# A change to a kernel

A Trainium2 kernel in Tile for eight cores. Each change is traced through the code before it is run; then its result is given, and at the end why.

## The inputs

From the reference program:

~~~python
D_MODEL = 1024
BATCH = 1
SEQ = 512
DEPTH = 1
GRID_W = 64
CTX_LEN = 256
RET_HEADS = 4
RET_QK = 128
RET_V = 256
RET_CHUNK = 128
RET_ROPE_BASE = 10000.0
MLA_HEADS = 8
MLA_NOPE = 64
MLA_ROPE = 32
MLA_V = 64
MLA_Q_RANK = 384
MLA_KV_RANK = 256
ROPE_BASE = 10000.0
Q_BLOCK = 128
D_FF = -(-8 * D_MODEL // (3 * 256)) * 256
IN_SPLITS = (RET_HEADS * RET_QK, RET_HEADS * RET_QK, RET_HEADS * RET_V, RET_HEADS * RET_V,
             MLA_Q_RANK, MLA_KV_RANK, MLA_ROPE, D_MODEL, D_MODEL)
IN_WIDTH = sum(IN_SPLITS)
LN_EPS = 1e-5
RMS_EPS = 1e-6
kernel_name = 'hybrid_retention_mla_prefix_dit_block'
_drawn_inputs = setup_float32
def setup_float32(seed: int = 0) -> dict:
    key = jax.random.key(0)
    ks = jax.random.split(key, 22)
    f32 = jnp.float32
    beta = (8.0 * DEPTH) ** -0.25
    def nrm(k, shape, scale):
        return jax.random.normal(k, shape, f32) * scale
    dec0 = jnp.log(jnp.exp2(5.0 + jnp.arange(RET_HEADS, dtype=f32)) - 1.0)
    return {
        'x': nrm(ks[0], (BATCH, SEQ, D_MODEL), 1.0),
        'c': nrm(ks[1], (BATCH, D_MODEL), 1.0),
        'ctx': nrm(ks[2], (BATCH, CTX_LEN, D_MODEL), 1.0),
        'c_ctx': nrm(ks[3], (D_MODEL,), 1.0),
        'w_ada': nrm(ks[4], (DEPTH, D_MODEL, 6 * D_MODEL), D_MODEL ** -0.5),
        'b_ada': nrm(ks[5], (DEPTH, 6 * D_MODEL), 0.02),
        'w_in': nrm(ks[6], (DEPTH, D_MODEL, IN_WIDTH), D_MODEL ** -0.5),
        'ret_decay_f': dec0 + nrm(ks[7], (DEPTH, RET_HEADS), 0.1),
        'ret_decay_b': dec0 + nrm(ks[8], (DEPTH, RET_HEADS), 0.1),
        'w_ret_o': nrm(ks[9], (DEPTH, RET_HEADS * RET_V, D_MODEL), beta * (RET_HEADS * RET_V) ** -0.5),
        'mla_q_norm': 1.0 + nrm(ks[10], (DEPTH, MLA_Q_RANK), 0.02),
        'w_uq': nrm(ks[11], (DEPTH, MLA_Q_RANK, MLA_HEADS * (MLA_NOPE + MLA_ROPE)), MLA_Q_RANK ** -0.5),
        'mla_kv_norm': 1.0 + nrm(ks[12], (DEPTH, MLA_KV_RANK), 0.02),
        'w_ukv': nrm(ks[13], (DEPTH, MLA_KV_RANK, MLA_HEADS * (MLA_NOPE + MLA_V)), MLA_KV_RANK ** -0.5),
        'w_mla_o': nrm(ks[14], (DEPTH, MLA_HEADS * MLA_V, D_MODEL), beta * (MLA_HEADS * MLA_V) ** -0.5),
        'w_out': nrm(ks[15], (DEPTH, D_MODEL, D_MODEL), beta * D_MODEL ** -0.5),
        'ln1_g': 1.0 + nrm(ks[16], (DEPTH, D_MODEL), 0.02),
        'ln1_b': nrm(ks[17], (DEPTH, D_MODEL), 0.02),
        'w_gu': nrm(ks[18], (DEPTH, D_MODEL, 2 * D_FF), D_MODEL ** -0.5),
        'w_down': nrm(ks[19], (DEPTH, D_FF, D_MODEL), beta * D_FF ** -0.5),
        'ln2_g': 1.0 + nrm(ks[20], (DEPTH, D_MODEL), 0.02),
        'ln2_b': nrm(ks[21], (DEPTH, D_MODEL), 0.02),
    }
def setup_float32(seed=0):
    import zlib
    import numpy as np
    out = dict(_drawn_inputs(seed))
    spreads = {}
    factors = {'ctx': 3.847,
     'b_ada': 3.48,
     'mla_q_norm': 8.0,
     'w_uq': 4.912,
     'mla_kv_norm': 8.0,
     'ln1_g': 2.773,
     'ln1_b': 2.757,
     'ln2_g': 2.942,
     'ln2_b': 2.748}
    for name, (base, spread) in spreads.items():
        noise = np.random.default_rng([zlib.crc32(name.encode()), seed]).standard_normal(out[name].shape)
        drawn = base * np.exp(spread * noise) if base else spread * noise
        out[name] = __import__('jax').numpy.asarray(drawn.astype(out[name].dtype))
    for name, factor in factors.items():
        out[name] = (out[name] * factor).astype(out[name].dtype)
    return out
def setup_inputs():
    return {k: jnp.asarray(v).astype(jnp.bfloat16) for k, v in setup_float32(0).items()}
~~~

## The kernel

This version passes the check below. Parts that the changes do not touch are left out, as marked.

~~~python
import numpy as np
import ml_dtypes
from concourse import mybir
import concourse.bass as bass
from concourse.kernels.custom_comms.operand import DstId, remote_transfer
from concourse.libnrt import PhysicalAddress, get_dma_mask_from_physical, logical_to_physical_core_id
BF = mybir.dt.bfloat16
F32 = mybir.dt.float32
HF = mybir.dt.float16
ACT = mybir.ActivationFunctionType
ALU = mybir.AluOpType
AX = mybir.AxisListType
C8 = ("core_a", "core_b", "hbm")
G8 = [list(range(8))]
ds = bass.ds
ALPHA = 2.0 ** 0.25
def input_shard_spec():
    return {"w_ada": (None, C8, None), "c": (None, C8), "c_ctx": (C8,)}
def _tables():
    bf = ml_dtypes.bfloat16
    t = {}
    t["ident"] = np.eye(128, dtype=np.float32).astype(bf)
# ... lines 23 to 33 left out
        own = slice(256 * u, 256 * u + 256)
# ... lines 35 to 43 left out
    for b, ps in enumerate((row, col)):
# ... lines 45 to 76 left out
    um = np.zeros((24, 14), np.float32)
    for q in range(24):
        um[q, q // 2] = 1.0
        um[q, 12] = -1.0 if q % 2 == 0 else 0.0
        um[q, 13] = float(q % 2)
# ... lines 82 to 90 left out
def kernel(tc, ins, outs):
    nc = tc.nc
    T = {k: nc.inline_tensor(v, name="tb_" + k) for k, v in _tables().items()}
    V, S, PE, GP, SY = nc.vector, nc.scalar, nc.tensor, nc.gpsimd, nc.sync
    with tc.sbuf_pool(name="sb", bufs=1) as sb, tc.psum_pool(name="ps", bufs=8) as pp:
        tags = {"w1": "A", "pT": "A", "wdn": "A", "wdq": "B", "bc": "B", "wg": "C", "mf": "C", "kvc": "D", "sil": "D",
                "va": "E", "acts": "E", "xs": "F", "fd": "F", "dexp": "G", "ubd": "G", "wro": "Q", "o2": "Q", "dtm": "J", "ax": "J", "il": "H", "q1": "H", "rel": "I",
                "q2": "I", "rtab": "L", "axa": "L", "hc": "M", "xa": "M",
                "esq": "N", "tq": "N", "wuq": "O", "tt": "O", "wada": "P", "late": "P"}
        def T_(name, shape, dt=BF):
            return sb.tile(list(shape), dt, name=name, tag=tags.get(name, name))
        def PS(shape=(128, 512), dt=F32):
            return pp.tile(list(shape), dt, name="ps", tag="ps")
        def load(dst, src, gate=None, eng=SY):
            i = eng.dma_start(out=dst, in_=src)
            if gate is not None:
                tc.add_manual_dep(i.ins, gate.ins.name,
                                  mybir.DependencyInfo(mybir.DependencyClass.Sync, mybir.DependencyReason.DATA), reason="pace")
            return i
        dum = T_("dum", (128, 2), F32)
        V.memset(dum[:], 0.0)
        S.activation(out=dum[:], in_=dum[:], func=ACT.Silu)
# ... lines 113 to 115 left out
        ident = T_("ident", (128, 128))
        load(ident[:], T["ident"][:, :])
        wada = T_("wada", (128, 6144))
# ... lines 119 to 126 left out
        ada2r = T_("ada2r", (128, 8, 32), F32)
        strx = T_("strx", (128, 2, 256))
        e2r = T_("e2r", (128, 8, 480), HF)
        retr = T_("retr", (128, 4, 512))
        mlr = T_("mlr", (128, 4, 256))
        zrv = T_("zrv", (128, 4, 512))
        tar = T_("tar", (128, 4, 512))
# ... lines 134 to 139 left out
        ET = mybir.EngineType
        with tc.collective(replica_groups=G8, shared_outs=[r[:] for r in recv], sems=len(names)) as cc, \
                tc.manual_schedule(engines={ET.PE, ET.DVE, ET.Activation, ET.Pool}):
            sem = {n: cc.sems[i] for i, n in enumerate(names)}
            def bcast(name, dst, src):
                inc = cc.remote_dma_broadcast_einops(dst, src, remote_sem=sem[name], repeat="R p f -> S p R f")
                cc.wait_inc(sem[name], inc, acquire=[dst])
            def send(name, items, acquire, only=None, local=None, fused=False):
                plans = {me: items(me) for me in range(8)}
                def mask(base, node, a, b):
                    pa, pb = (logical_to_physical_core_id(base + r, node, trn_type="TRN2") for r in (a, b))
                    return get_dma_mask_from_physical(pa, pb), pb
                def count(base, node, me):
                    return sum(bin(mask(base, node, s, me)[0]).count("1") for s in range(8) for it in plans[s] if it[0] == me)
                total = 0
                for arm in tc.SwitchCoreId([ET.Pool], n=512):
                    me = arm.logical % 8
                    base = arm.logical - me
                    if fused:
                        per = 16 // len(plans[me])
                        trs = []
                        for i, (r, dst, src) in enumerate(plans[me]):
                            m, pd = mask(base, arm.node_id_4, me, r)
                            mine = ((1 << per) - 1) << (i * per)
                            assert m & mine == mine
                            pa = PhysicalAddress.from_phys(pd, node_id=arm.node_id_4)
                            trs.append(remote_transfer(dst_ids=[DstId(rid=pa.rid, pnc=pa.pnc)], dma_engine_mask=mine, remote_sem=sem[name].sem, src=src, dst=dst))
                        cc.remote_dma_fused(trs)
                        total = 16
                        continue
                    for r, dst, src in plans[me]:
                        m, pd = mask(base, arm.node_id_4, me, r)
                        pa = PhysicalAddress.from_phys(pd, node_id=arm.node_id_4)
                        cc.remote_dma(dst, src, remote_sem=sem[name], pid=pa.pnc, routing_id=pa.rid, dma_engine_mask=m,
                                      local_sem=sem[name + "L"] if local is not None else None)
                    if local is not None:
                        n_l = sum(bin(mask(base, arm.node_id_4, me, r)[0]).count("1") for r, _, _ in plans[me])
                        cc.wait_inc(sem[name + "L"], n_l, acquire_for_writing=local, block_collective=True)
                    total = count(base, arm.node_id_4, me)
                    if only is not None and me == only:
                        cc.wait_inc(sem[name], total, acquire=acquire)
                if only is None:
                    cc.wait_inc(sem[name], total, acquire=acquire)
            def quad(me):
                return [me - me % 4 + i for i in range(4)]
            decr = T_("decr", (128, 2))
# ... lines 186 to 198 left out
            load(pc[:], T["pc"][:, :, :][ds(pid, 1), :, :].rearrange("a p f -> (a p) f"), eng=GP)
            half = T_("half", (128, 2), F32)
            GP.memset(half[:], -0.5)
            def warm(n):
                w_ = PS()
                for _ in range(n):
                    PE.matmul(w_[:], lhsT=ones[:, 0:128], rhs=ones[:], start=True, stop=True)
# ... lines 206 to 390 left out
            def vmm(t):
                for k in range(8):
                    PE.matmul(pvv[:, t, :], lhsT=hT[:, k, t * 128:(t + 1) * 128], rhs=w1[:, k, 256:512], start=k == 0, stop=k == 7)
# ... lines 394 to 404 left out
            pck = PS((128, 384))
            for k in range(8):
                PE.matmul(pck[:], lhsT=hc[:, k, :], rhs=w1[:, k, 128:512], start=k == 0, stop=k == 7)
            for i in (1, 5, 0, 4):
                V.tensor_scalar(out=kd[:, i, :], in0=pck[:, 0:128], scalar1=dm[:, 1024 + i:1025 + i], scalar2=None, op0=ALU.mult)
            vc = T_("vc", (128, 256))
            S.copy(out=vc[:], in_=pck[:, 128:384])
            pat_ = PS((128, 2, 256))
            for j in range(2):
                PE.matmul(pat_[:, j, :], lhsT=kq[:, 0, j * 128:(j + 1) * 128], rhs=kq[:, 1, :], start=True, stop=True)
            wuhs = wuh[:].rearrange("p c h (b s e) -> p (c h) b s e", s=2, e=8)
            for s_ in range(2):
                V.tensor_copy(out=wuhs[:, :, 6:8, s_, :], in_=wuhs[:, :, 4:6, 1 - s_, :])
            psp = PS((128, 2, 256))
            pso = PS((128, 2, 256))
            sts = T_("sts", (128, 2, 256))
# ... lines 421 to 432 left out
            load(wro[:], ins["w_ret_o"][0].rearrange("(k p) c -> p k c", p=128)[:, :, ds(g * 256, 256)], gST)
            wmo = T_("wmo", (128, 4, 256))
            load(wmo[:], ins["w_mla_o"][0].rearrange("(k p) c -> p k c", p=128)[:, :, ds(g * 256, 256)], gST)
            for hh in range(2):
                V.tensor_copy(out=kTa[64:96, hh, :].rearrange("p (r t) -> p r t", r=8), in_=e2r[64:96, :, 192:288])
            pq = [PS((128, 256)) for _ in range(2)]
            for hh in range(2):
                for c in range(3):
                    PE.matmul(pq[hh][:], lhsT=wuh[:, c, hh, :], rhs=e2r[:, 0:4, 288 + c * 64:352 + c * 64], start=c == 0, stop=c == 2)
            qa = T_("qa", (128, 2, 256), HF)
            q1 = T_("q1", (128, 2, 256), F32)
            q2 = T_("q2", (128, 2, 256), F32)
# ... lines 445 to 456 left out
                for nn in range(2):
                    S.copy(out=kTa[0:64, hh, nn * 384:(nn + 1) * 384], in_=pk[nn][64 * hh:64 * hh + 64, :])
            S.copy(out=sto[:], in_=pso[:])
            at = T_("at", (128, 2, 256))
            qd = T_("qd", (128, 2, 256))
            kvc = T_("kvc", (128, 2, 768), HF)
            for c in range(2):
                GP.tensor_copy(out=kvc[:, c, :].rearrange("p (r t) -> p r t", r=8), in_=e2r[:, :, c * 96:c * 96 + 96])
            gt = T_("gt", (128, 4, 256))
            def gates(i):
                pg = PS((128, 2, 256))
                for dc in range(2):
                    for k in range(8):
                        PE.matmul(pg[:, dc, :], lhsT=wg[:, k, (i * 2 + dc) * 128:(i * 2 + dc + 1) * 128], rhs=hT[:, k, :], start=k == 0, stop=k == 7)
                S.activation(out=gt[:, i * 2:i * 2 + 2, :], in_=pg[:], func=ACT.Tanh, scale=0.5)
# ... lines 472 to 474 left out
            gQ, gP = [], []
            def s_max(hh):
                for qt in range(2):
                    for nn in range(2):
                        psc = PS((128, 384))
                        PE.matmul(psc[:], lhsT=qa[0:96, hh, qt * 128:(qt + 1) * 128], rhs=kTa[0:96, hh, nn * 384:(nn + 1) * 384], start=True, stop=True)
                        V.tensor_reduce(out=mx[:, hh * 2 + qt, nn:nn + 1], in_=psc[:], axis=AX.X, op=ALU.max)
                hs = slice(hh * 2, hh * 2 + 2)
                V.tensor_tensor(out=nm[:, hs], in0=mx[:, hs, 0], in1=mx[:, hs, 1], op=ALU.max)
                V.tensor_scalar(out=zt[:, hs, 96], in0=nm[:, hs], scalar1=-1.0 / 64, scalar2=None, op0=ALU.mult)
                V.scalar_tensor_tensor(out=zt[:, hs, 97], in0=nm[:, hs], scalar=-1.0 / 64, in1=zt[:, hs, 96], op0=ALU.mult, op1=ALU.subtract)
            def s_row(hh):
                pz = PS((128, 2, 128))
                for i in range(2):
                    PE.matmul(pz[:, i, :], lhsT=zt[:, hh * 2 + i, :], rhs=ident[:], start=True, stop=True)
                gQ.append(V.tensor_copy(out=qa[96:98, hh, :], in_=pz[96:98, :, :].rearrange("p i q -> p (i q)")))
            def s_exp(hh):
                for kk in range(3):
                    psc = PS((128, 2, 256))
                    for j in range(2):
                        kt = kk * 2 + j
                        PE.matmul(psc[:, j, :], lhsT=kTa[0:98, hh, kt * 128:(kt + 1) * 128], rhs=qa[0:98, hh, :], start=True, stop=True)
                    gP.append(S.activation(out=pT[:, hh, kk * 2:kk * 2 + 2, :], in_=psc[:], func=ACT.Exp))
# ... lines 498 to 500 left out
            wguv = ins["w_gu"][0].rearrange("(k p) c -> p k c", p=128)
            def load_wgu(k, gate):
                for ab in range(2):
                    load(wgu[:, k:k + 2, ab, :], wguv[:, k:k + 2, ds(g * 704 + 2816 * ab, 704)], gate)
            s_max(0)
            V.tensor_tensor(out=at[:].rearrange("p j i -> p (j i)"), in0=pat_[:].rearrange("p j i -> p (j i)"), in1=dm[:, 0:512], op=ALU.mult)
            psg = PS((128, 2, 256))
            for t in range(2):
                for k in range(8):
                    PE.matmul(psg[:, t, :], lhsT=hT[:, k, t * 128:(t + 1) * 128], rhs=w1[:, k, 512:768], start=k == 0, stop=k == 7)
            s_row(0)
            V.tensor_tensor(out=qd[:], in0=kq[:, 1:2, :].broadcast_to([128, 2, 256]), in1=dm[:, 512:1024].rearrange("p (a b) -> p a b", a=2), op=ALU.mult)
            s_exp(0)
            load_wgu(0, gQ[0])
            po = [PS((128, 256)) for _ in range(2)]
# ... lines 516 to 519 left out
                    PE.matmul(po[it][:], lhsT=qd[:, d, it * 128:(it + 1) * 128], rhs=sto[:, d, :], start=False, stop=False)
                for d in range(2):
                    PE.matmul(po[it][:], lhsT=qd[:, d, it * 128:(it + 1) * 128], rhs=strx[:, d, :], start=False, stop=d == 1)
            sgt = T_("sgt", (128, 2, 256))
            S.activation(out=sgt[:], in_=psg[:], func=ACT.Tanh, scale=0.5)
            bst = T_("bst", (128, 2, 6), F32)
            bag = T_("bag", (128, 2, 2), F32)
            s_max(1)
            for it in range(2):
                V.bn_stats(out=bst[:, it, :], in_=po[it][:])
                V.bn_aggr(out=bag[:, it, :], in_=bst[:, it, :])
            rs = T_("rs", (128, 2), F32)
            V.tensor_scalar(out=rs[:], in0=bag[:, :, 1], scalar1=4.0, scalar2=4e-5, op0=ALU.mult, op1=ALU.add)
            GP.tensor_tensor(out=rs[:], in0=rs[:], in1=half[:, 0:2], op=ALU.pow)
            s_row(1)
            s_exp(1)
            V.scalar_tensor_tensor(out=sg[:].rearrange("p a b -> p (a b)"), in0=sgt[:].rearrange("p a b -> p (a b)"), scalar=1.0, in1=psg[:].rearrange("p a b -> p (a b)"), op0=ALU.add, op1=ALU.mult)
            load_wgu(2, gQ[0])
            load_wgu(4, gQ[1])
            ro = T_("ro", (128, 2, 256))
            rr = T_("rr", (128, 2, 256))
            for it in range(2):
                V.tensor_scalar(out=ro[:, it, :], in0=po[it][:], scalar1=bag[:, it, 0:1], scalar2=rs[:, it:it + 1], op0=ALU.subtract, op1=ALU.mult)
                V.tensor_tensor(out=rr[:, it, :], in0=ro[:, it, :], in1=sg[:, it, :], op=ALU.mult)
            for kk in range(2):
                pvm = PS((128, 3, 2, 64))
                for j in range(3):
                    kt = kk * 3 + j
                    for c in range(2):
                        PE.matmul(pvm[:, j].rearrange("p h e -> p (h e)"), lhsT=kvc[:, c, kt * 128:(kt + 1) * 128], rhs=wkh[:, c, 1].rearrange("p h e -> p (h e)"), start=c == 0, stop=c == 1)
                V.tensor_copy(out=va[:, kk * 3:kk * 3 + 3, :, 0:64], in_=pvm[:])
            pa2 = PS((128, 32))
            for j in range(32):
                PE.matmul(pa2[:, j:j + 1], lhsT=wada[:, 2048 + j * 128:2048 + (j + 1) * 128], rhs=sc[:, 0:1], start=True, stop=True)
            ada2 = T_("ada2", (128, 32), F32)
            V.tensor_copy(out=ada2[:], in_=pa2[:])
            ptr = PS((128, 2, 256), BF)
            for it in range(2):
                for vv in range(2):
                    PE.transpose(ptr[:, vv, it * 128:(it + 1) * 128], rr[:, it, vv * 128:(vv + 1) * 128], ident[:])
            rets = T_("rets", (128, 512))
            gRT = V.tensor_copy(out=rets[:], in_=ptr[:].rearrange("p a b -> p (a b)"))
            bcast("A2", ada2r[:], ada2[:])
            send("RT", lambda me: [(r, retr[:, me % 4, :], rets[:]) for r in quad(me)], [retr[:]])
            S.activation(out=dum[:], in_=lg[:, 0:2], func=ACT.Silu)
            gates(0)
            pm = PS((128, 4, 65))
            for hh in range(2):
                for qt in range(2):
# ... lines 569 to 571 left out
            V.reciprocal(out=rc[:], in_=pm[:, :, 64])
            om = T_("om", (128, 4, 64))
            V.tensor_tensor(out=om[:], in0=pm[:, :, 0:64], in1=rc[:].unsqueeze(2).broadcast_to([128, 4, 64]), op=ALU.mult)
            warm(2)
            pmt = PS((128, 256), BF)
            for qt in range(2):
                PE.transpose(pmt[:, qt * 128:(qt + 1) * 128], om[:, qt * 2:qt * 2 + 2, :].rearrange("p h e -> p (h e)"), ident[:])
            mls = T_("mls", (128, 256))
            gML = V.tensor_copy(out=mls[:], in_=pmt[:])
            send("ML", lambda me: [(r, mlr[:, me % 4, :], mls[:]) for r in quad(me)], [mlr[:]])
            load_wgu(6, gRT)
            wdn = T_("wdn", (128, 6, 1024))
            for f0, f1 in ((0, 2), (2, 4), (4, 5)):
                load(wdn[:, f0:f1, :], ins["w_down"][0, ds(g * 704 + f0 * 128, (f1 - f0) * 128), :].rearrange("(c p) d -> p c d", p=128), gML)
# ... lines 586 to 590 left out
                for k in range(8):
                    PE.matmul(pzr[dc][:], lhsT=wro[:, k, dc * 128:(dc + 1) * 128], rhs=retr[:, k // 2, (k % 2) * 256:(k % 2) * 256 + 256], start=k == 0, stop=k == 7)
                V.scalar_tensor_tensor(out=zr[:, dc, :], in0=gt[:, dc, :], scalar=1.0, in1=pzr[dc][:], op0=ALU.add, op1=ALU.mult)
            pzm = [PS((128, 256)) for _ in range(2)]
            zm = T_("zm", (128, 2, 256))
            zz = T_("zz", (128, 512))
            for dc in range(2):
                for k in range(4):
                    PE.matmul(pzm[dc][:], lhsT=wmo[:, k, dc * 128:(dc + 1) * 128], rhs=mlr[:, k, :], start=k == 0, stop=k == 3)
                V.scalar_tensor_tensor(out=zm[:, dc, :], in0=gt[:, 2 + dc, :], scalar=1.0, in1=pzm[dc][:], op0=ALU.add, op1=ALU.mult)
                gZ = V.tensor_tensor(out=zz[:, dc * 256:(dc + 1) * 256], in0=zr[:, dc, :], in1=zm[:, dc, :], op=ALU.add)
            send("Z", lambda me: [(r, zrv[:, me % 4, :], zz[:]) for r in quad(me)], [zrv[:]])
            m2 = T_("m2", (128, 32), F32)
            V.tensor_reduce(out=m2[:], in_=ada2r[:].rearrange("p r f -> p f r"), axis=AX.X, op=ALU.add)
            V.tensor_tensor(out=m2[:], in0=m2[:], in1=vcol[:, 16:48], op=ALU.add)
            own = T_("own", (128, 3, 2), F32)
            AB = T_("AB", (128, 2, 8), F32)
            V.scalar_tensor_tensor(out=AB[:, 0, :], in0=m2[:, 16:24], scalar=1.0, in1=vcol[:, 48:56], op0=ALU.add, op1=ALU.mult)
            V.tensor_scalar(out=own[:, 0, :], in0=m2[:, ds(g * 2, 2)], scalar1=0.5, scalar2=None, op0=ALU.mult)
            V.tensor_copy(out=own[:, 1, :], in_=AB[:, 0, ds(g * 2, 2)])
            V.tensor_tensor(out=own[:, 2, :], in0=own[:, 0, :], in1=own[:, 1, :], op=ALU.mult)
            pxq = PS((128, 2, 256), BF)
            for dc in range(2):
                for t in range(2):
# ... lines 615 to 617 left out
            axa = T_("axa", (128, 2, 256), F32)
            for dc in range(2):
                V.tensor_scalar(out=axa[:, dc, :], in0=ax[:, dc, :], scalar1=own[:, 1, dc:dc + 1], scalar2=None, op0=ALU.mult)
            g2c = T_("g2c", (128, 8))
            V.tensor_copy(out=g2c[:], in_=m2[:, 24:32])
            V.scalar_tensor_tensor(out=AB[:, 1, :], in0=m2[:, 16:24], scalar=1.0, in1=vcol[:, 56:64], op0=ALU.add, op1=ALU.mult)
            V.tensor_tensor(out=AB[:, 1, :], in0=AB[:, 1, :], in1=m2[:, 8:16], op=ALU.add)
            ABb = T_("ABb", (128, 8, 2))
            V.tensor_copy(out=ABb[:].rearrange("p k a -> p a k"), in_=AB[:])
            late = T_("late", (128, 4096))
            g2b = late[:, 0:1024]
            for kk in range(2):
# ... lines 630 to 633 left out
            pu = PS((128, 12, 2))
            def col_sums(f0, f1):
                for f in range(f0, f1):
                    m = 128 if f < 5 else 64
                    for ab in range(2):
                        for k in range(8):
                            PE.matmul(pu[0:m, f * 2 + ab, :], lhsT=wgu[:, k, ab, f * 128:f * 128 + m], rhs=ABb[:, k, :], start=k == 0, stop=k == 7)
            col_sums(0, 1)
            py = [PS((128, 256)) for _ in range(2)]
            ta = T_("ta", (128, 512))
            for dc in range(2):
# ... lines 645 to 660 left out
                        PE.matmul(pss[:, t, i:i + 1], lhsT=src[:, dc, t * 128:(t + 1) * 128], rhs=ones[:, 0:1], start=dc == 0, stop=dc == 1)
            sth = T_("sth", (128, 4), F32)
            gTO = V.tensor_copy(out=sth[:], in_=pss[:].rearrange("p t i -> p (t i)"))
            send("TO", lambda me: [(r, str_[:, me % 4, :], sth[:]) for r in quad(me)]
                 + [(r, trr[:, me % 4, :], tt[:, r % 4].rearrange("q c t p -> q (c t p)")) for r in quad(me)], [str_[:], trr[:]], fused=True)
            bc = T_("bc", (128, 3072))
            for i, nme in enumerate(("ln1_g", "ln1_b")):
# ... lines 668 to 672 left out
            load(gsel[:], T["gsel"][:, :], gTO)
            g4 = T_("g4", (128, 128), F32)
            load(g4[:], T["g4"][:, :], gTO)
            col_sums(1, 6)
            V.tensor_copy(out=us[:, 0:10, :], in_=pu[:, 0:10, :])
            V.tensor_copy(out=us[0:64, 10:12, :], in_=pu[0:64, 10:12, :])
            pf = [None] * 6
            def ffn1(f):
                m = 128 if f < 5 else 64
                pf[f] = PS((128, 2, 256))
                for ab in range(2):
                    for k in range(8):
                        PE.matmul(pf[f][0:m, ab, :], lhsT=wgu[:, k, ab, f * 128:f * 128 + m], rhs=tar[:, k // 2, (k % 2) * 256:(k % 2) * 256 + 256], start=(k == 0 and ab == 0), stop=False)
            st4 = T_("st4", (128, 2, 2), F32)
            mn = T_("mn", (128, 2), F32)
            va_ = T_("va_", (128, 2), F32)
            rs2 = T_("rs2", (128, 2), F32)
            sd = T_("sd", (128, 2), F32)
            mrl = T_("mrl", (128, 2, 12, 2))
            rhl = T_("rhl", (128, 2, 2))
            ffn1(0)
            put = PS((24, 128), BF)
            PE.transpose(put[:], us[:].rearrange("p j a -> p (j a)"), ident[:])
            ubd = T_("ubd", (24, 12, 128))
            V.tensor_tensor(out=ubd[:], in0=put[:].unsqueeze(1).broadcast_to([24, 12, 128]), in1=um[:, 0:12].unsqueeze(2).broadcast_to([24, 12, 128]), op=ALU.mult)
            V.tensor_reduce(out=st4[:].rearrange("p t i -> p (t i)"), in_=str_[:].rearrange("p r f -> p f r"), axis=AX.X, op=ALU.add)
            V.tensor_scalar(out=mn[:], in0=st4[:, :, 0], scalar1=-1.0 / 1024, scalar2=None, op0=ALU.mult)
            V.tensor_scalar(out=va_[:], in0=st4[:, :, 1], scalar1=1.0 / 1024, scalar2=1e-5, op0=ALU.mult, op1=ALU.add)
# ... lines 701 to 705 left out
            V.tensor_copy(out=rhl[:, 0, :], in_=rs2[:])
            V.tensor_tensor(out=rhl[:, 1, :], in0=rs2[:], in1=rhl[:, 0, :], op=ALU.subtract)
            ffn1(1)
            prs = PS((128, 256))
            pmr = PS((24, 256))
            for t in range(2):
                PE.matmul(pmr[:, t * 128:(t + 1) * 128], lhsT=mrl[:, t].rearrange("p j a -> p (j a)"), rhs=ident[:], start=True, stop=True)
# ... lines 713 to 720 left out
            acts = T_("acts", (128, 6, 256))
            def ffn1_close(f):
                m = 128 if f < 5 else 64
                for ab in range(2):
                    PE.matmul(pf[f][0:m, ab, :], lhsT=ubd[:, f * 2 + ab, 0:m], rhs=mr[:], start=False, stop=ab == 1)
                V.tensor_tensor(out=mf[0:m, f], in0=pf[f][0:m], in1=rstd[0:m].unsqueeze(1).broadcast_to([m, 2, 256]), op=ALU.mult)
                S.activation(out=sil[0:m, f, :], in_=mf[0:m, f, 0, :], func=ACT.Silu)
            def ffn1_act(f):
                m = 128 if f < 5 else 64
                V.tensor_tensor(out=acts[0:m, f, :].rearrange("p (t m q) -> p m t q", t=2, m=4), in0=sil[0:m, f, :].rearrange("p (m t q) -> p m t q", t=2, m=4),
                                in1=mf[0:m, f, 1, :].rearrange("p (m t q) -> p m t q", t=2, m=4), op=ALU.mult)
# ... lines 732 to 738 left out
            def ffn2_mm(t, f0, f1):
                for dh in (1, 0):
                    if f0 == 0:
                        pd[t][dh] = PS()
                    for f in range(f0, f1):
                        m = 128 if f < 5 else 64
                        PE.matmul(pd[t][dh][:], lhsT=acts[0:m, f, t * 128:(t + 1) * 128], rhs=wdn[0:m, f, dh * 512:(dh + 1) * 512], start=f == 0, stop=f == 5)
            def ffn2(t):
                S.copy(out=fd[:, t, 512:1024], in_=pd[t][1][:])
                V.tensor_tensor(out=fd[:, t, 0:512], in0=pd[t][0][:], in1=g2b[:, 0:512], op=ALU.mult)
                send("F%d" % t, lambda me: [(r, fr[32 * (me % 4):32 * (me % 4) + 32, t, :], fd[32 * (r % 4):32 * (r % 4) + 32, t, :]) for r in quad(me)], [fr[:, t, :]])
            pr = [None, None]
            def ln2a(t):
# ... lines 752 to 760 left out
                PE.matmul(pst[:], lhsT=g4[:], rhs=a2[:, t, 0:2], start=True, stop=True)
                V.tensor_copy(out=a2[:, t, 2:4], in_=pst[:])
                V.scalar_tensor_tensor(out=r2[:, t, 0:1], in0=a2[:, t, 2:3], scalar=a2[:, t, 2:3], in1=a2[:, t, 3:4], op0=ALU.mult, op1=ALU.subtract)
                V.tensor_scalar(out=r2[:, t, 0:1], in0=r2[:, t, 0:1], scalar1=-1.0, scalar2=1e-5, op0=ALU.mult, op1=ALU.add)
                GP.tensor_tensor(out=r2[:, t, 0:1], in0=r2[:, t, 0:1], in1=half[:, 0:1], op=ALU.pow)
            def ln2b(t):
                V.tensor_scalar(out=o1[:, t, :], in0=pr[t][:], scalar1=a2[:, t, 2:3], scalar2=r2[:, t, 0:1], op0=ALU.subtract, op1=ALU.mult)
                V.tensor_tensor(out=o1[:, t, :], in0=o1[:, t, :], in1=bc[:, 2048:2304], op=ALU.mult)
                V.tensor_tensor(out=o2[:, t, :], in0=o1[:, t, :], in1=bc[:, 2304:2560], op=ALU.add)
                send("N%d" % t, lambda me: [(0, fin[:, t, me, :], o2[:, t, :])], [fin[:, t]], only=0)
            def scale_wdn(f):
                m = 128 if f < 5 else 64
                GP.tensor_tensor(out=wdn[0:m, f, 512:1024], in0=wdn[0:m, f, 512:1024], in1=g2b[0:m, 512:1024], op=ALU.mult)
# ... lines 774 to 779 left out
            frs = T_("frs", (64, 1), F32)
            xn = late[0:64, 1024:2048]
            xa = T_("xa", (64, 1024), HF)
            ffn1(2)
            ffn1_close(0)
            ffn1_act(0)
            for k in range(8):
# ... lines 787 to 808 left out
            ffn1_close(5)
            ffn1_act(4)
            ffn1_act(5)
            ffn2_mm(0, 0, 4)
            ffn2_mm(1, 0, 2)
            ffn2_mm(0, 4, 6)
            ffn2(0)
# ... lines 816 to 826 left out
~~~

## The check

Each version is built for the chip and then run in the instruction-level simulator with its race detector on. The run must end, and the outputs must be finite and agree with the reference within bounds. A version can fail by a data race, a semaphore race, a deadlock, NaN or inf, wrong values, a read of memory that it has not written, or a refusal by the build. The simulator fills memory that was never written with NaN and refuses most reads of bytes that still belong to an earlier tile. Tile gives a tile its slot at its first write; tiles of one tag take their slots in the order in which the code first writes them, while other ready work may be reordered; a deadlock over slots is found when the kernel is built. The race detector takes semaphore waits and drains, with what follows from them, as order. Queue order serves between TensorE's matmuls and transposes, except in the row-tile case below; on another engine it does not order a compute instruction's write after an earlier compute instruction's read, whatever the distance. It also counts as data races, when nothing orders them, two engines on one PSUM bank and 32-partition quadrant, reads included; two matmuls from different row tiles of one tiling mode into one bank and quadrant; and two Pool instructions in which different Q7 cores both read or both write the same 16 partitions, the cores being counted from each operand's start partition. A wait on an engine's compute instruction covers its earlier compute instructions. Most reads of SBUF or PSUM bytes last written under another tensor's name are refused, padding included.

## Change 1, to the kernel above

~~~diff
--- before.py
+++ after.py
@@ -199,6 +199,8 @@
             load(pc[:], T["pc"][:, :, :][ds(pid, 1), :, :].rearrange("a p f -> (a p) f"), eng=GP)
             half = T_("half", (128, 2), F32)
             GP.memset(half[:], -0.5)
+            eps = T_("eps", (128, 1), F32)
+            GP.memset(eps[:], 1e-5)
             def warm(n):
                 w_ = PS()
                 for _ in range(n):
@@ -405,16 +407,25 @@
             pck = PS((128, 384))
             for k in range(8):
                 PE.matmul(pck[:], lhsT=hc[:, k, :], rhs=w1[:, k, 128:512], start=k == 0, stop=k == 7)
+            wuhs = wuh[:].rearrange("p c h (b s e) -> p (c h) b s e", s=2, e=8)
+            for s_ in range(2):
+                V.tensor_copy(out=wuhs[:, :, 6:8, s_, :], in_=wuhs[:, :, 4:6, 1 - s_, :])
             for i in (1, 5, 0, 4):
                 V.tensor_scalar(out=kd[:, i, :], in0=pck[:, 0:128], scalar1=dm[:, 1024 + i:1025 + i], scalar2=None, op0=ALU.mult)
             vc = T_("vc", (128, 256))
             S.copy(out=vc[:], in_=pck[:, 128:384])
+            pq = [PS((128, 256)) for _ in range(2)]
+            for hh in range(2):
+                for c in range(3):
+                    PE.matmul(pq[hh][:], lhsT=wuh[:, c, hh, :], rhs=e2r[:, 0:4, 288 + c * 64:352 + c * 64], start=c == 0, stop=c == 2)
             pat_ = PS((128, 2, 256))
             for j in range(2):
                 PE.matmul(pat_[:, j, :], lhsT=kq[:, 0, j * 128:(j + 1) * 128], rhs=kq[:, 1, :], start=True, stop=True)
-            wuhs = wuh[:].rearrange("p c h (b s e) -> p (c h) b s e", s=2, e=8)
-            for s_ in range(2):
-                V.tensor_copy(out=wuhs[:, :, 6:8, s_, :], in_=wuhs[:, :, 4:6, 1 - s_, :])
+            for hh in range(2):
+                V.tensor_copy(out=kTa[64:96, hh, :].rearrange("p (r t) -> p r t", r=8), in_=e2r[64:96, :, 192:288])
+            at = T_("at", (128, 2, 256))
+            qd = T_("qd", (128, 2, 256))
+            V.tensor_tensor(out=at[:].rearrange("p j i -> p (j i)"), in0=pat_[:].rearrange("p j i -> p (j i)"), in1=dm[:, 0:512], op=ALU.mult)
             psp = PS((128, 2, 256))
             pso = PS((128, 2, 256))
             sts = T_("sts", (128, 2, 256))
@@ -433,12 +444,6 @@
             load(wro[:], ins["w_ret_o"][0].rearrange("(k p) c -> p k c", p=128)[:, :, ds(g * 256, 256)], gST)
             wmo = T_("wmo", (128, 4, 256))
             load(wmo[:], ins["w_mla_o"][0].rearrange("(k p) c -> p k c", p=128)[:, :, ds(g * 256, 256)], gST)
-            for hh in range(2):
-                V.tensor_copy(out=kTa[64:96, hh, :].rearrange("p (r t) -> p r t", r=8), in_=e2r[64:96, :, 192:288])
-            pq = [PS((128, 256)) for _ in range(2)]
-            for hh in range(2):
-                for c in range(3):
-                    PE.matmul(pq[hh][:], lhsT=wuh[:, c, hh, :], rhs=e2r[:, 0:4, 288 + c * 64:352 + c * 64], start=c == 0, stop=c == 2)
             qa = T_("qa", (128, 2, 256), HF)
             q1 = T_("q1", (128, 2, 256), F32)
             q2 = T_("q2", (128, 2, 256), F32)
@@ -457,8 +462,7 @@
                 for nn in range(2):
                     S.copy(out=kTa[0:64, hh, nn * 384:(nn + 1) * 384], in_=pk[nn][64 * hh:64 * hh + 64, :])
             S.copy(out=sto[:], in_=pso[:])
-            at = T_("at", (128, 2, 256))
-            qd = T_("qd", (128, 2, 256))
+            V.tensor_tensor(out=qd[:], in0=kq[:, 1:2, :].broadcast_to([128, 2, 256]), in1=dm[:, 512:1024].rearrange("p (a b) -> p a b", a=2), op=ALU.mult)
             kvc = T_("kvc", (128, 2, 768), HF)
             for c in range(2):
                 GP.tensor_copy(out=kvc[:, c, :].rearrange("p (r t) -> p r t", r=8), in_=e2r[:, :, c * 96:c * 96 + 96])
@@ -503,13 +507,8 @@
                 for ab in range(2):
                     load(wgu[:, k:k + 2, ab, :], wguv[:, k:k + 2, ds(g * 704 + 2816 * ab, 704)], gate)
             s_max(0)
-            V.tensor_tensor(out=at[:].rearrange("p j i -> p (j i)"), in0=pat_[:].rearrange("p j i -> p (j i)"), in1=dm[:, 0:512], op=ALU.mult)
-            psg = PS((128, 2, 256))
-            for t in range(2):
-                for k in range(8):
-                    PE.matmul(psg[:, t, :], lhsT=hT[:, k, t * 128:(t + 1) * 128], rhs=w1[:, k, 512:768], start=k == 0, stop=k == 7)
+            s_max(1)
             s_row(0)
-            V.tensor_tensor(out=qd[:], in0=kq[:, 1:2, :].broadcast_to([128, 2, 256]), in1=dm[:, 512:1024].rearrange("p (a b) -> p a b", a=2), op=ALU.mult)
             s_exp(0)
             load_wgu(0, gQ[0])
             po = [PS((128, 256)) for _ in range(2)]
@@ -520,27 +519,25 @@
                     PE.matmul(po[it][:], lhsT=qd[:, d, it * 128:(it + 1) * 128], rhs=sto[:, d, :], start=False, stop=False)
                 for d in range(2):
                     PE.matmul(po[it][:], lhsT=qd[:, d, it * 128:(it + 1) * 128], rhs=strx[:, d, :], start=False, stop=d == 1)
-            sgt = T_("sgt", (128, 2, 256))
-            S.activation(out=sgt[:], in_=psg[:], func=ACT.Tanh, scale=0.5)
+            s_row(1)
+            s_exp(1)
+            load_wgu(2, gQ[0])
+            load_wgu(4, gQ[0])
+            load_wgu(6, gQ[1])
             bst = T_("bst", (128, 2, 6), F32)
             bag = T_("bag", (128, 2, 2), F32)
-            s_max(1)
             for it in range(2):
                 V.bn_stats(out=bst[:, it, :], in_=po[it][:])
                 V.bn_aggr(out=bag[:, it, :], in_=bst[:, it, :])
             rs = T_("rs", (128, 2), F32)
             V.tensor_scalar(out=rs[:], in0=bag[:, :, 1], scalar1=4.0, scalar2=4e-5, op0=ALU.mult, op1=ALU.add)
             GP.tensor_tensor(out=rs[:], in0=rs[:], in1=half[:, 0:2], op=ALU.pow)
-            s_row(1)
-            s_exp(1)
-            V.scalar_tensor_tensor(out=sg[:].rearrange("p a b -> p (a b)"), in0=sgt[:].rearrange("p a b -> p (a b)"), scalar=1.0, in1=psg[:].rearrange("p a b -> p (a b)"), op0=ALU.add, op1=ALU.mult)
-            load_wgu(2, gQ[0])
-            load_wgu(4, gQ[1])
-            ro = T_("ro", (128, 2, 256))
-            rr = T_("rr", (128, 2, 256))
-            for it in range(2):
-                V.tensor_scalar(out=ro[:, it, :], in0=po[it][:], scalar1=bag[:, it, 0:1], scalar2=rs[:, it:it + 1], op0=ALU.subtract, op1=ALU.mult)
-                V.tensor_tensor(out=rr[:, it, :], in0=ro[:, it, :], in1=sg[:, it, :], op=ALU.mult)
+            psg = PS((128, 2, 256))
+            for t in range(2):
+                for k in range(8):
+                    PE.matmul(psg[:, t, :], lhsT=hT[:, k, t * 128:(t + 1) * 128], rhs=w1[:, k, 512:768], start=k == 0, stop=k == 7)
+            sgt = T_("sgt", (128, 2, 256))
+            S.activation(out=sgt[:], in_=psg[:], func=ACT.Tanh, scale=0.5)
             for kk in range(2):
                 pvm = PS((128, 3, 2, 64))
                 for j in range(3):
@@ -548,21 +545,12 @@
                     for c in range(2):
                         PE.matmul(pvm[:, j].rearrange("p h e -> p (h e)"), lhsT=kvc[:, c, kt * 128:(kt + 1) * 128], rhs=wkh[:, c, 1].rearrange("p h e -> p (h e)"), start=c == 0, stop=c == 1)
                 V.tensor_copy(out=va[:, kk * 3:kk * 3 + 3, :, 0:64], in_=pvm[:])
-            pa2 = PS((128, 32))
-            for j in range(32):
-                PE.matmul(pa2[:, j:j + 1], lhsT=wada[:, 2048 + j * 128:2048 + (j + 1) * 128], rhs=sc[:, 0:1], start=True, stop=True)
-            ada2 = T_("ada2", (128, 32), F32)
-            V.tensor_copy(out=ada2[:], in_=pa2[:])
-            ptr = PS((128, 2, 256), BF)
+            ro = T_("ro", (128, 2, 256))
+            rr = T_("rr", (128, 2, 256))
+            V.scalar_tensor_tensor(out=sg[:].rearrange("p a b -> p (a b)"), in0=sgt[:].rearrange("p a b -> p (a b)"), scalar=1.0, in1=psg[:].rearrange("p a b -> p (a b)"), op0=ALU.add, op1=ALU.mult)
             for it in range(2):
-                for vv in range(2):
-                    PE.transpose(ptr[:, vv, it * 128:(it + 1) * 128], rr[:, it, vv * 128:(vv + 1) * 128], ident[:])
-            rets = T_("rets", (128, 512))
-            gRT = V.tensor_copy(out=rets[:], in_=ptr[:].rearrange("p a b -> p (a b)"))
-            bcast("A2", ada2r[:], ada2[:])
-            send("RT", lambda me: [(r, retr[:, me % 4, :], rets[:]) for r in quad(me)], [retr[:]])
-            S.activation(out=dum[:], in_=lg[:, 0:2], func=ACT.Silu)
-            gates(0)
+                V.tensor_scalar(out=ro[:, it, :], in0=po[it][:], scalar1=bag[:, it, 0:1], scalar2=rs[:, it:it + 1], op0=ALU.subtract, op1=ALU.mult)
+                V.tensor_tensor(out=rr[:, it, :], in0=ro[:, it, :], in1=sg[:, it, :], op=ALU.mult)
             pm = PS((128, 4, 65))
             for hh in range(2):
                 for qt in range(2):
@@ -572,14 +560,30 @@
             V.reciprocal(out=rc[:], in_=pm[:, :, 64])
             om = T_("om", (128, 4, 64))
             V.tensor_tensor(out=om[:], in0=pm[:, :, 0:64], in1=rc[:].unsqueeze(2).broadcast_to([128, 4, 64]), op=ALU.mult)
-            warm(2)
+            pa2 = PS((128, 32))
+            for j in range(32):
+                PE.matmul(pa2[:, j:j + 1], lhsT=wada[:, 2048 + j * 128:2048 + (j + 1) * 128], rhs=sc[:, 0:1], start=True, stop=True)
+            ptr = PS((128, 2, 256), BF)
+            for it in range(2):
+                for vv in range(2):
+                    PE.transpose(ptr[:, vv, it * 128:(it + 1) * 128], rr[:, it, vv * 128:(vv + 1) * 128], ident[:])
             pmt = PS((128, 256), BF)
             for qt in range(2):
                 PE.transpose(pmt[:, qt * 128:(qt + 1) * 128], om[:, qt * 2:qt * 2 + 2, :].rearrange("p h e -> p (h e)"), ident[:])
             mls = T_("mls", (128, 256))
+            rets = T_("rets", (128, 512))
+            gRT = V.tensor_copy(out=rets[:], in_=ptr[:].rearrange("p a b -> p (a b)"))
+            send("RT", lambda me: [(r, retr[:, me % 4, :], rets[:]) for r in quad(me)], [retr[:]])
             gML = V.tensor_copy(out=mls[:], in_=pmt[:])
             send("ML", lambda me: [(r, mlr[:, me % 4, :], mls[:]) for r in quad(me)], [mlr[:]])
-            load_wgu(6, gRT)
+            ada2 = T_("ada2", (128, 32), F32)
+            V.tensor_copy(out=ada2[:], in_=pa2[:])
+            bcast("A2", ada2r[:], ada2[:])
+            S.activation(out=dum[:], in_=lg[:, 0:2], func=ACT.Silu)
+            gates(0)
+            wf5 = T_("wf5", (128, 8, 128))
+            for ab in range(2):
+                S.copy(out=wf5[:, :, 64 * ab:64 * ab + 64], in_=wgu[:, :, ab, 640:704])
             wdn = T_("wdn", (128, 6, 1024))
             for f0, f1 in ((0, 2), (2, 4), (4, 5)):
                 load(wdn[:, f0:f1, :], ins["w_down"][0, ds(g * 704 + f0 * 128, (f1 - f0) * 128), :].rearrange("(c p) d -> p c d", p=128), gML)
@@ -591,6 +595,21 @@
                 for k in range(8):
                     PE.matmul(pzr[dc][:], lhsT=wro[:, k, dc * 128:(dc + 1) * 128], rhs=retr[:, k // 2, (k % 2) * 256:(k % 2) * 256 + 256], start=k == 0, stop=k == 7)
                 V.scalar_tensor_tensor(out=zr[:, dc, :], in0=gt[:, dc, :], scalar=1.0, in1=pzr[dc][:], op0=ALU.add, op1=ALU.mult)
+            m2 = T_("m2", (128, 32), F32)
+            V.tensor_reduce(out=m2[:], in_=ada2r[:].rearrange("p r f -> p f r"), axis=AX.X, op=ALU.add)
+            V.tensor_tensor(out=m2[:], in0=m2[:], in1=vcol[:, 16:48], op=ALU.add)
+            own = T_("own", (128, 3, 2), F32)
+            AB = T_("AB", (128, 2, 8), F32)
+            V.scalar_tensor_tensor(out=AB[:, 0, :], in0=m2[:, 16:24], scalar=1.0, in1=vcol[:, 48:56], op0=ALU.add, op1=ALU.mult)
+            V.tensor_scalar(out=own[:, 0, :], in0=m2[:, ds(g * 2, 2)], scalar1=0.5, scalar2=None, op0=ALU.mult)
+            V.tensor_copy(out=own[:, 1, :], in_=AB[:, 0, ds(g * 2, 2)])
+            V.tensor_tensor(out=own[:, 2, :], in0=own[:, 0, :], in1=own[:, 1, :], op=ALU.mult)
+            g2c = T_("g2c", (128, 8))
+            V.tensor_copy(out=g2c[:], in_=m2[:, 24:32])
+            V.scalar_tensor_tensor(out=AB[:, 1, :], in0=m2[:, 16:24], scalar=1.0, in1=vcol[:, 56:64], op0=ALU.add, op1=ALU.mult)
+            V.tensor_tensor(out=AB[:, 1, :], in0=AB[:, 1, :], in1=m2[:, 8:16], op=ALU.add)
+            ABb = T_("ABb", (128, 8, 2))
+            V.tensor_copy(out=ABb[:].rearrange("p k a -> p a k"), in_=AB[:])
             pzm = [PS((128, 256)) for _ in range(2)]
             zm = T_("zm", (128, 2, 256))
             zz = T_("zz", (128, 512))
@@ -600,15 +619,6 @@
                 V.scalar_tensor_tensor(out=zm[:, dc, :], in0=gt[:, 2 + dc, :], scalar=1.0, in1=pzm[dc][:], op0=ALU.add, op1=ALU.mult)
                 gZ = V.tensor_tensor(out=zz[:, dc * 256:(dc + 1) * 256], in0=zr[:, dc, :], in1=zm[:, dc, :], op=ALU.add)
             send("Z", lambda me: [(r, zrv[:, me % 4, :], zz[:]) for r in quad(me)], [zrv[:]])
-            m2 = T_("m2", (128, 32), F32)
-            V.tensor_reduce(out=m2[:], in_=ada2r[:].rearrange("p r f -> p f r"), axis=AX.X, op=ALU.add)
-            V.tensor_tensor(out=m2[:], in0=m2[:], in1=vcol[:, 16:48], op=ALU.add)
-            own = T_("own", (128, 3, 2), F32)
-            AB = T_("AB", (128, 2, 8), F32)
-            V.scalar_tensor_tensor(out=AB[:, 0, :], in0=m2[:, 16:24], scalar=1.0, in1=vcol[:, 48:56], op0=ALU.add, op1=ALU.mult)
-            V.tensor_scalar(out=own[:, 0, :], in0=m2[:, ds(g * 2, 2)], scalar1=0.5, scalar2=None, op0=ALU.mult)
-            V.tensor_copy(out=own[:, 1, :], in_=AB[:, 0, ds(g * 2, 2)])
-            V.tensor_tensor(out=own[:, 2, :], in0=own[:, 0, :], in1=own[:, 1, :], op=ALU.mult)
             pxq = PS((128, 2, 256), BF)
             for dc in range(2):
                 for t in range(2):
@@ -618,12 +628,6 @@
             axa = T_("axa", (128, 2, 256), F32)
             for dc in range(2):
                 V.tensor_scalar(out=axa[:, dc, :], in0=ax[:, dc, :], scalar1=own[:, 1, dc:dc + 1], scalar2=None, op0=ALU.mult)
-            g2c = T_("g2c", (128, 8))
-            V.tensor_copy(out=g2c[:], in_=m2[:, 24:32])
-            V.scalar_tensor_tensor(out=AB[:, 1, :], in0=m2[:, 16:24], scalar=1.0, in1=vcol[:, 56:64], op0=ALU.add, op1=ALU.mult)
-            V.tensor_tensor(out=AB[:, 1, :], in0=AB[:, 1, :], in1=m2[:, 8:16], op=ALU.add)
-            ABb = T_("ABb", (128, 8, 2))
-            V.tensor_copy(out=ABb[:].rearrange("p k a -> p a k"), in_=AB[:])
             late = T_("late", (128, 4096))
             g2b = late[:, 0:1024]
             for kk in range(2):
@@ -634,11 +638,14 @@
             pu = PS((128, 12, 2))
             def col_sums(f0, f1):
                 for f in range(f0, f1):
-                    m = 128 if f < 5 else 64
-                    for ab in range(2):
+                    for ab in range(2 if f < 5 else 1):
                         for k in range(8):
-                            PE.matmul(pu[0:m, f * 2 + ab, :], lhsT=wgu[:, k, ab, f * 128:f * 128 + m], rhs=ABb[:, k, :], start=k == 0, stop=k == 7)
-            col_sums(0, 1)
+                            PE.matmul(pu[:, f * 2 + ab, :], lhsT=wgu[:, k, ab, f * 128:f * 128 + 128] if f < 5 else wf5[:, k, :], rhs=ABb[:, k, :], start=k == 0, stop=k == 7)
+            col_sums(0, 6)
+            V.tensor_copy(out=us[:, 0:11, :], in_=pu[:, 0:11, :])
+            put = PS((24, 128), BF)
+            PE.transpose(put[:], us[:].rearrange("p j a -> p (j a)"), ident[:])
+            ubd = T_("ubd", (24, 12, 128))
             py = [PS((128, 256)) for _ in range(2)]
             ta = T_("ta", (128, 512))
             for dc in range(2):
@@ -661,6 +668,7 @@
                         PE.matmul(pss[:, t, i:i + 1], lhsT=src[:, dc, t * 128:(t + 1) * 128], rhs=ones[:, 0:1], start=dc == 0, stop=dc == 1)
             sth = T_("sth", (128, 4), F32)
             gTO = V.tensor_copy(out=sth[:], in_=pss[:].rearrange("p t i -> p (t i)"))
+            V.tensor_tensor(out=ubd[:], in0=put[:].unsqueeze(1).broadcast_to([24, 12, 128]), in1=um[:, 0:12].unsqueeze(2).broadcast_to([24, 12, 128]), op=ALU.mult)
             send("TO", lambda me: [(r, str_[:, me % 4, :], sth[:]) for r in quad(me)]
                  + [(r, trr[:, me % 4, :], tt[:, r % 4].rearrange("q c t p -> q (c t p)")) for r in quad(me)], [str_[:], trr[:]], fused=True)
             bc = T_("bc", (128, 3072))
@@ -673,16 +681,18 @@
             load(gsel[:], T["gsel"][:, :], gTO)
             g4 = T_("g4", (128, 128), F32)
             load(g4[:], T["g4"][:, :], gTO)
-            col_sums(1, 6)
-            V.tensor_copy(out=us[:, 0:10, :], in_=pu[:, 0:10, :])
-            V.tensor_copy(out=us[0:64, 10:12, :], in_=pu[0:64, 10:12, :])
+            warm(7)
             pf = [None] * 6
             def ffn1(f):
-                m = 128 if f < 5 else 64
+                if f == 5:
+                    pf[5] = PS((128, 256))
+                    for k in range(8):
+                        PE.matmul(pf[5][:], lhsT=wf5[:, k, :], rhs=tar[:, k // 2, (k % 2) * 256:(k % 2) * 256 + 256], start=k == 0, stop=False)
+                    return
                 pf[f] = PS((128, 2, 256))
                 for ab in range(2):
                     for k in range(8):
-                        PE.matmul(pf[f][0:m, ab, :], lhsT=wgu[:, k, ab, f * 128:f * 128 + m], rhs=tar[:, k // 2, (k % 2) * 256:(k % 2) * 256 + 256], start=(k == 0 and ab == 0), stop=False)
+                        PE.matmul(pf[f][:, ab, :], lhsT=wgu[:, k, ab, f * 128:f * 128 + 128], rhs=tar[:, k // 2, (k % 2) * 256:(k % 2) * 256 + 256], start=(k == 0 and ab == 0), stop=False)
             st4 = T_("st4", (128, 2, 2), F32)
             mn = T_("mn", (128, 2), F32)
             va_ = T_("va_", (128, 2), F32)
@@ -691,10 +701,6 @@
             mrl = T_("mrl", (128, 2, 12, 2))
             rhl = T_("rhl", (128, 2, 2))
             ffn1(0)
-            put = PS((24, 128), BF)
-            PE.transpose(put[:], us[:].rearrange("p j a -> p (j a)"), ident[:])
-            ubd = T_("ubd", (24, 12, 128))
-            V.tensor_tensor(out=ubd[:], in0=put[:].unsqueeze(1).broadcast_to([24, 12, 128]), in1=um[:, 0:12].unsqueeze(2).broadcast_to([24, 12, 128]), op=ALU.mult)
             V.tensor_reduce(out=st4[:].rearrange("p t i -> p (t i)"), in_=str_[:].rearrange("p r f -> p f r"), axis=AX.X, op=ALU.add)
             V.tensor_scalar(out=mn[:], in0=st4[:, :, 0], scalar1=-1.0 / 1024, scalar2=None, op0=ALU.mult)
             V.tensor_scalar(out=va_[:], in0=st4[:, :, 1], scalar1=1.0 / 1024, scalar2=1e-5, op0=ALU.mult, op1=ALU.add)
@@ -706,6 +712,7 @@
             V.tensor_copy(out=rhl[:, 0, :], in_=rs2[:])
             V.tensor_tensor(out=rhl[:, 1, :], in0=rs2[:], in1=rhl[:, 0, :], op=ALU.subtract)
             ffn1(1)
+            ffn1(2)
             prs = PS((128, 256))
             pmr = PS((24, 256))
             for t in range(2):
@@ -721,9 +728,14 @@
             acts = T_("acts", (128, 6, 256))
             def ffn1_close(f):
                 m = 128 if f < 5 else 64
-                for ab in range(2):
-                    PE.matmul(pf[f][0:m, ab, :], lhsT=ubd[:, f * 2 + ab, 0:m], rhs=mr[:], start=False, stop=ab == 1)
-                V.tensor_tensor(out=mf[0:m, f], in0=pf[f][0:m], in1=rstd[0:m].unsqueeze(1).broadcast_to([m, 2, 256]), op=ALU.mult)
+                if f == 5:
+                    PE.matmul(pf[5][:], lhsT=ubd[:, 10, :], rhs=mr[:], start=False, stop=True)
+                    for ab in range(2):
+                        V.tensor_tensor(out=mf[0:64, 5, ab, :], in0=pf[5][64 * ab:64 * ab + 64], in1=rstd[64 * ab:64 * ab + 64], op=ALU.mult)
+                else:
+                    for ab in range(2):
+                        PE.matmul(pf[f][:, ab, :], lhsT=ubd[:, f * 2 + ab, :], rhs=mr[:], start=False, stop=ab == 1)
+                    V.tensor_tensor(out=mf[:, f], in0=pf[f][:], in1=rstd[:].unsqueeze(1).broadcast_to([128, 2, 256]), op=ALU.mult)
                 S.activation(out=sil[0:m, f, :], in_=mf[0:m, f, 0, :], func=ACT.Silu)
             def ffn1_act(f):
                 m = 128 if f < 5 else 64
@@ -761,12 +773,11 @@
                 PE.matmul(pst[:], lhsT=g4[:], rhs=a2[:, t, 0:2], start=True, stop=True)
                 V.tensor_copy(out=a2[:, t, 2:4], in_=pst[:])
                 V.scalar_tensor_tensor(out=r2[:, t, 0:1], in0=a2[:, t, 2:3], scalar=a2[:, t, 2:3], in1=a2[:, t, 3:4], op0=ALU.mult, op1=ALU.subtract)
-                V.tensor_scalar(out=r2[:, t, 0:1], in0=r2[:, t, 0:1], scalar1=-1.0, scalar2=1e-5, op0=ALU.mult, op1=ALU.add)
-                GP.tensor_tensor(out=r2[:, t, 0:1], in0=r2[:, t, 0:1], in1=half[:, 0:1], op=ALU.pow)
+                S.activation(out=r2[:, t, 1:2], in_=r2[:, t, 0:1], func=ACT.Sqrt, scale=-1.0, bias=eps[:])
             def ln2b(t):
-                V.tensor_scalar(out=o1[:, t, :], in0=pr[t][:], scalar1=a2[:, t, 2:3], scalar2=r2[:, t, 0:1], op0=ALU.subtract, op1=ALU.mult)
-                V.tensor_tensor(out=o1[:, t, :], in0=o1[:, t, :], in1=bc[:, 2048:2304], op=ALU.mult)
-                V.tensor_tensor(out=o2[:, t, :], in0=o1[:, t, :], in1=bc[:, 2304:2560], op=ALU.add)
+                V.scalar_tensor_tensor(out=o1[:, t, :], in0=pr[t][:], scalar=a2[:, t, 2:3], in1=bc[:, 2048:2304], op0=ALU.subtract, op1=ALU.mult)
+                V.reciprocal(out=r2[:, t, 0:1], in_=r2[:, t, 1:2])
+                V.scalar_tensor_tensor(out=o2[:, t, :], in0=o1[:, t, :], scalar=r2[:, t, 0:1], in1=bc[:, 2304:2560], op0=ALU.mult, op1=ALU.add)
                 send("N%d" % t, lambda me: [(0, fin[:, t, me, :], o2[:, t, :])], [fin[:, t]], only=0)
             def scale_wdn(f):
                 m = 128 if f < 5 else 64
@@ -780,7 +791,6 @@
             frs = T_("frs", (64, 1), F32)
             xn = late[0:64, 1024:2048]
             xa = T_("xa", (64, 1024), HF)
-            ffn1(2)
             ffn1_close(0)
             ffn1_act(0)
             for k in range(8):
@@ -809,6 +819,7 @@
             ffn1_close(5)
             ffn1_act(4)
             ffn1_act(5)
+            S.activation(out=dum[:], in_=half[:], func=ACT.Sqrt, scale=-1.0)
             ffn2_mm(0, 0, 4)
             ffn2_mm(1, 0, 2)
             ffn2_mm(0, 4, 6)
~~~

### Trace

1. Hunks in order:
 - `eps`, a new (128,1) F32 tile, set by a Pool memset.
 - The `wuhs` copies, the `pq` matmuls, the `kTa[64:96]` copies and the `at` product move up, around `pat_`. `qd` moves to after the `sto` copy.
 - `s_max(1)` moves up beside `s_max(0)`. The `psg` matmuls, which read `w1` and `hT`, move from before `s_row(0)` to after `s_exp(1)`. `load_wgu(4)` and `load_wgu(6)` get new gates.
 - `sg`, `ro`, `rr`, `pa2`, `ptr`, `pmt`, RT, ML, A2 and `gates(0)` are reordered. `warm(2)` goes.
 - `wf5`, new (128,8,128) BF, tag `wf5`, is filled by ACT from `wgu`.
 - `m2`, `own`, `AB`, `ABb` and `g2c` move before `pzm`.
 - `col_sums` runs for all f at once, with f=5 merged into `pu[:, 10, :]`. `us`, `put` and `ubd` move up. `warm(7)` is added.
 - `ffn1`/`ffn1_close` for f=5 use one (128,256) tile. `ffn1(2)` moves up.
 - LN2 uses ACT Sqrt into `r2[:, t, 1:2]`, a reciprocal and two fused vector operations. A dummy Sqrt is added.

2. `eps`: `GP.memset(eps[:], 1e-5)` writes all 128 partitions, and the only reader is `bias=eps[:]`, much later and tracked by Tile. A [128,1] fp32 bias is a legal ACTIVATE operand. Closed.

3. Early attention hunk. PSUM has `bufs=8` under the one tag `ps`, a bank each. From `pck` on the new order is pck, pq0, pq1, pat_, psp, pso. `pat_` is now read by `at` on the Vector engine before `psp` is written, so it leaves sooner than before. `pq` lives on to the rotary lines (left out). That is at most six tiles here, apart from earlier ones such as `pvv`. The copy of `wuhs` 6:8 still precedes the `pq` matmuls, which read `wuh` in full. No cycle appears in the printed lines.

4. The moved `psg` needs its inputs followed: `PE.matmul(psg[:, t, :], lhsT=hT[...], rhs=w1[:, k, 512:768], ...)`. Which slot does `w1` occupy? The table says `"w1": "A", "pT": "A", "wdn": "A"`, and the pool is `tc.sbuf_pool(name="sb", bufs=1)`. So `w1` and `pT` share one slot, and `pT` can be given it only after the last access of `w1`.

5. Who first writes `pT`, and when? `gP.append(S.activation(out=pT[:, hh, kk * 2:kk * 2 + 2, :], in_=psc[:], func=ACT.Exp))` in `s_exp(0)` is the first printed write. Before the change the last printed read of `w1`, by `psg`, stood before `s_row(0)` and `s_exp(0)`, so PE finished with `w1` and the exps then started. Now `psg` stands after `s_exp(0)`, the `po` matmuls, `s_row(1)` and `s_exp(1)`. The first Exp on ACT therefore waits for the `psg` matmuls, which come later in the code. The question is whether PE can reach `psg` without any Exp having run.

6. PE by hand from `s_row(0)`, with no Exp done:
 - The eight `psc` tiles of `s_max(0)` and `s_max(1)` are each read by one `tensor_reduce` on the Vector engine and released. `pz` of `s_row(0)` is released by the copy into `qa[96:98, 0, :]`. Live: 0.
 - `s_exp(0)`: kk=0, 1, 2 take three `psc` tiles. Their only reader is the blocked Exp. Live: 3.
 - `po[0]`, `po[1]`: read by `bn_stats` and then by `ro`, which comes after `sg`. Live: 5.
 - `s_row(1)`: `pz` makes 6, and the Vector copy into `qa[96:98, 1, :]` releases it. That copy needs `zt`, which `s_max(1)` already gave. Live: 5.
 - `s_exp(1)`: kk=0 makes 6, kk=1 makes 7, kk=2 makes 8. Each one's only reader is an Exp. Live: 8.
 - `psg = PS((128, 2, 256))`: the ninth tile of the tag, with eight slots held.

7. Can any of the eight be freed? The six `psc` tiles are freed only by Exps, and each Exp writes `pT`, which waits for slot A. The two `po` tiles are freed by `V.tensor_scalar(out=ro[:, it, :], in0=po[it][:], ...)`. That stands on the Vector queue after `va` and after `sg`. `sg` reads `psg` and `sgt`, and `sgt` is computed from `psg`. The `va` copies read `pvm`, whose matmuls are also after `psg` on PE. So both `po` tiles wait on `psg` as well.

8. Could `psg` be taken out of order? PE, DVE, Activation and Pool are in `tc.manual_schedule(engines=...)`. Besides, tiles of tag `ps` get their slots at first writes in code order, so the six `psc` and two `po` tiles precede `psg` on every schedule. Tiles left from before this region would only make the shortage worse. The cycle is: Exp waits for slot A; slot A waits for the `psg` matmuls; `psg` waits for a bank; the banks wait for Exp or for `ro`. It does not depend on timing.

9. The `wgu` gates: `gQ` holds two entries once `s_row(1)` has been called, and `load_wgu(6, gQ[1])` comes after. The index is valid. `wf5` is written in halves 0:64 and 64:128 over all eight k, after every `wgu` load, and is read by `col_sums` and `ffn1(5)`. Covered in full.

10. f=5 arithmetic: `pu[:, 10, :]` holds 64 gate and 64 up columns, and `ubd[:, 10, :]` picks rows 20 and 21 through `um[q, q // 2]`. `pf[5]` starts at k=0 and stops in the close, in its own bank. The product of `pf[5][64:128]` and `rstd[64:128]` has one PSUM and one SBUF input, which does not meet the two-SBUF-input hazard that the Trainium skill describes for VectorE. The shift to output partition 0 resembles the printed `kTa[0:64]` copy.

11. `us`: `us[:, 0:11, :]` leaves `us[:, 11, :]` unwritten here, yet the transpose reads all 24 columns. The old code also left `us[64:128, 10:12, :]` unwritten in the printed lines, so an initial memset is in lines left out. Whether it covers partitions 0 to 63 of column 11 cannot be seen. This would be a later fault at most.

12. LN2: the stored value is mean² − E[x²], so scale −1.0 and bias 1e-5 give var + eps. (pr − mean)·g·rstd + b is the same function as before. The width of `r2` is in lines left out. The dummy Sqrt reads −0.5 from `half` with scale −1.0, which is finite.

13. Moved RT, ML and A2 sends: `rets`, `mls` and `ada2` are each written before their sends, with the same semaphore names and counts. `m2` still follows the A2 broadcast. Nothing breaks here.

14. Weighing: steps 4 to 8 give a cycle that is certain on every schedule, over slot A and the eight PSUM banks. It comes before any value could reach `us` or `r2`. Those two open points are only possible, and the one over `us` is later. The forecast is a deadlock over slots, to be found when the kernel is built.

Verdict before the run: it deadlocks (chance of passing: 4 in 100).

### Result

The version deadlocked.

~~~text
concourse.bass_interp.DeadlockException: Deadlock detected!
Tile pT_5653 (needed by I-5694, InstActivation from kernel.py::501) is waiting for a slot of tag 'A' of pool 'sb' (bufs=1); all of that tag's slots are held by w1_217.
Tile ps_5750 (needed by I-5751, InstMatmult from kernel.py::538) is waiting for a slot of tag 'ps' (without tag= or offset=, a tile's tag is its name) of pool 'ps' (bufs=8); all of that tag's slots are held by ps_5691, ps_5695, ps_5699, ps_5705, ps_5706, ps_5723, ps_5727, ps_5731.
If the tiles on a line above must be live at the same time, raise bufs= for their tag or give some of them another tag.
Core 0, ins I-5698, InstActivation from kernel.py::501 deadlocked waiting for instruction I-5694, InstActivation from kernel.py::501 to start in instruction I-5698
Core 0, ins I-5702, InstActivation from kernel.py::501 deadlocked waiting for instruction I-5698, InstActivation from kernel.py::501 to start in instruction I-5702
Core 0, ins I-5752, InstMatmult from kernel.py::538 deadlocked waiting for instruction I-5751, InstMatmult from kernel.py::538 to start in instruction I-5752
Core 0, ins I-5753, InstMatmult from kernel.py::538 deadlocked waiting for instruction I-5752, InstMatmult from kernel.py::538 to start in instruction I-5753
Core 0, ins I-5756, InstMatmult from kernel.py::538 deadlocked waiting for instruction I-5755, Ins
~~~

## Trying a fix

Steps 4 to 8 found this: `pT_5653` waits for tag `A`, held by `w1_217`. `ps_5750` is `psg`; its eight named holders are the six `psc` and two `po` tiles. `w1` must be read before the first Exp, so the `psg` matmuls belong before `s_exp(0)`.

~~~diff
--- before.py
+++ after.py
@@ -509,4 +509,8 @@
             s_max(0)
             s_max(1)
+            psg = PS((128, 2, 256))
+            for t in range(2):
+                for k in range(8):
+                    PE.matmul(psg[:, t, :], lhsT=hT[:, k, t * 128:(t + 1) * 128], rhs=w1[:, k, 512:768], start=k == 0, stop=k == 7)
             s_row(0)
             s_exp(0)
@@ -533,8 +537,4 @@
             V.tensor_scalar(out=rs[:], in0=bag[:, :, 1], scalar1=4.0, scalar2=4e-5, op0=ALU.mult, op1=ALU.add)
             GP.tensor_tensor(out=rs[:], in0=rs[:], in1=half[:, 0:2], op=ALU.pow)
-            psg = PS((128, 2, 256))
-            for t in range(2):
-                for k in range(8):
-                    PE.matmul(psg[:, t, :], lhsT=hT[:, k, t * 128:(t + 1) * 128], rhs=w1[:, k, 512:768], start=k == 0, stop=k == 7)
             sgt = T_("sgt", (128, 2, 256))
             S.activation(out=sgt[:], in_=psg[:], func=ACT.Tanh, scale=0.5)
~~~

The `psg` matmuls need only `hT`, `w1` and one bank, so slot A falls free before the first Exp and each `psc` drains. `psg` and the two `po` tiles then hold three banks up to `sg` and `ro`, which leaves five for `psc`, `pz` and `pvm`. No tile or byte is added. An open risk is one that the deadlock hid: column 11 of `us`, whose initial write is not printed. Chance of passing: 75 in 100.

The patched version passed the check.

The pass confirms that reading `w1` before `s_exp(0)` breaks the cycle, and it raised no fault over column 11 of `us`; the patched version was not run on a chip. The patch cures the fault and gives up one part of the change, the later place of the `psg` matmuls. "Must" holds only while `w1` and `pT` share tag "A"; the entry for `pT` in `tags` is another place to mend. Nor do the matmuls have to stand before `s_exp(0)` in the code: by the count in step 6, placed just before `s_row(1)` they would find three `psc` and two `po` tiles held and take a sixth bank, after which the Exps could run. That place was not tried.

## Why change 1 failed

The rule that decides the case comes from `tags` and the pool's `bufs=1`: `w1` and `pT` have one slot between them, so `pT` gets it only after the last access of `w1`. In the passing kernel the shared tag was harmless, because the `psg` matmuls stood before `s_row(0)` and `s_exp(0)` and waited for no Exp.

On a chip. The build stops while the instructions are being ordered, so no program exists and nothing reaches a chip.

The trace in hindsight. Steps 4 to 8 decided it, and they hold.

Step 11 supposed a memset in lines left out, and step 12 left the width of `r2` open. The patched version keeps `us[:, 0:11, :]`, the Sqrt and the reciprocal unchanged, so the check raised neither doubt as a fault. The same pass bears out steps 9, 10 and 13 in the simulator.

To carry over. When a read of a tile is moved later past the first write of another tile that shares its single-slot tag, follow the blocked writer and count the PSUM tiles that stay held until that writer or the moved read has run, here six `psc` and two `po`. If they fill the pool before the moved read gets its own bank, the build deadlocks; if a bank is left and nothing else blocks the read, the writer only waits.
